# A change to a kernel

A Trainium2 kernel in Tile. Each change is traced through the code before it is run; then its result is given, and at the end why.

## The inputs

From the reference program:

~~~python
D_MODEL = 1024
BATCH = 1
SEQ = 1024
DEPTH = 2
N_HEADS = 16
HEAD_DIM = D_MODEL // N_HEADS
HD = N_HEADS * HEAD_DIM
ROT_DIM = HEAD_DIM // 4
ROPE_THETA = 500000.0
Q_BLOCK = 128
N_KV_GROUPS = 2
HEADS_PER_GROUP = N_HEADS // N_KV_GROUPS
CMP_LEN = 32
CMP_STRIDE = 16
CMP_HIDDEN = 256
SLC_LEN = 64
SLC_TOPK = 16
WIN = 512
D_FF = 2816
CONV_W = 3
N_A_LAYERS = (DEPTH + 1) // 2
N_B_LAYERS = DEPTH // 2
RMS_EPS = 1e-6
NEG = -1e30
FORCED_SCORE = 1e6
FORGET_BIAS = 3.0
kernel_name = "yoco_fox_nsa_convffn"
_drawn_inputs = setup_inputs
def setup_inputs(seed: int = 0) -> dict:
    key = jax.random.key(seed)
    ks = jax.random.split(key, 32)
    f32 = jnp.float32
    nrm = lambda k, shape, s: jax.random.normal(k, shape, f32) * s
    gain = lambda k, shape: 1.0 + 0.02 * jax.random.normal(k, shape, f32)
    D, F, G = D_MODEL, D_FF, N_KV_GROUPS
    return {
        "x": jax.random.normal(ks[0], (BATCH, SEQ, D), f32),
        "positions": jnp.broadcast_to(jnp.arange(SEQ, dtype=jnp.int32), (BATCH, SEQ)),
        "a_norm": gain(ks[1], (N_A_LAYERS, D)),
        "a_w_in": nrm(ks[2], (N_A_LAYERS, D, 3 * HD + N_HEADS), D ** -0.5),
        "a_b_f": FORGET_BIAS + 0.1 * jax.random.normal(ks[3], (N_A_LAYERS, N_HEADS), f32),
        "a_q_gain": gain(ks[4], (N_A_LAYERS, HEAD_DIM)),
        "a_k_gain": gain(ks[5], (N_A_LAYERS, HEAD_DIM)),
        "a_w_out": nrm(ks[6], (N_A_LAYERS, HD, D), HD ** -0.5),
        "kv_norm": gain(ks[7], (D,)),
        "kv_w": nrm(ks[8], (D, 6 * G * HEAD_DIM), D ** -0.5),
        "kc_pe": nrm(ks[9], (CMP_LEN, HEAD_DIM), 0.02),
        "vc_pe": nrm(ks[10], (CMP_LEN, HEAD_DIM), 0.02),
        "kc_w1": nrm(ks[11], (CMP_LEN * HEAD_DIM, CMP_HIDDEN), (CMP_LEN * HEAD_DIM) ** -0.5),
        "kc_w2": nrm(ks[12], (CMP_HIDDEN, HEAD_DIM), CMP_HIDDEN ** -0.5),
        "vc_w1": nrm(ks[13], (CMP_LEN * HEAD_DIM, CMP_HIDDEN), (CMP_LEN * HEAD_DIM) ** -0.5),
        "vc_w2": nrm(ks[14], (CMP_HIDDEN, HEAD_DIM), CMP_HIDDEN ** -0.5),
        "kc_gain": gain(ks[15], (HEAD_DIM,)),
        "ks_gain": gain(ks[16], (HEAD_DIM,)),
        "kw_gain": gain(ks[17], (HEAD_DIM,)),
        "b_norm": gain(ks[18], (N_B_LAYERS, D)),
        "b_w_in": nrm(ks[19], (N_B_LAYERS, D, HD + 3 * N_HEADS), D ** -0.5),
        "b_b_gate": nrm(ks[20], (N_B_LAYERS, 3 * N_HEADS), 0.01),
        "b_q_gain": gain(ks[21], (N_B_LAYERS, HEAD_DIM)),
        "b_w_out": nrm(ks[22], (N_B_LAYERS, HD, D), HD ** -0.5),
        "f_norm": gain(ks[23], (DEPTH, D)),
        "f_w_up": nrm(ks[24], (DEPTH, D, 2 * F), D ** -0.5),
        "f_conv_w": nrm(ks[25], (DEPTH, CONV_W, 2 * F), CONV_W ** -0.5),
        "f_conv_b": nrm(ks[26], (DEPTH, 2 * F), 0.01),
        "f_w_down": nrm(ks[27], (DEPTH, F, D), F ** -0.5),
    }
def setup_inputs(seed=0):
    import zlib
    import numpy as np
    out = dict(_drawn_inputs(seed))
    spreads = {}
    factors = {'a_norm': 4.803,
     'a_q_gain': 8.0,
     'a_k_gain': 8.0,
     'kv_norm': 8.0,
     'kc_pe': 8.0,
     'vc_pe': 58.699,
     'kc_gain': 8.0,
     'ks_gain': 8.0,
     'kw_gain': 8.0,
     'b_norm': 8.0,
     'b_b_gate': 59.015,
     'b_q_gain': 8.0,
     'f_norm': 2.794,
     'f_conv_b': 5.599}
    for name, (base, spread) in spreads.items():
        noise = np.random.default_rng([zlib.crc32(name.encode()), seed]).standard_normal(out[name].shape)
        drawn = base * np.exp(spread * noise) if base else spread * noise
        out[name] = __import__('jax').numpy.asarray(drawn.astype(out[name].dtype))
    for name, factor in factors.items():
        out[name] = (out[name] * factor).astype(out[name].dtype)
    return out
~~~

## The kernel

This version passes the check below. Parts that the changes do not touch are left out, as marked.

~~~python
# ... lines 1 to 3 stand in the diff
from concourse import mybir
FT = mybir.dt.float32
FR = mybir.dt.float32r
BF = mybir.dt.bfloat16
I32 = mybir.dt.int32
AF = mybir.ActivationFunctionType
OP = mybir.AluOpType
AX = mybir.AxisListType
PSUM = bass.MemoryType.PSUM
DRAM = bass.MemoryType.DRAM
P = 128
T = 1024
D = 1024
NT = T // P
ND = D // P
H = 16
HD = 64
G = 2
F = 2816
# ... lines 23 to 25 left out
NCMP = (T - 32) // 16 + 1
ROPE_INV = [1.0, 0.1939227432012558, 0.03760603070259094, 0.007292664609849453, 0.0014142135623842478,
            0.00027424818836152554, 5.3182957344688475e-05, 1.0313385246263351e-05]
LOG1P = [1.0, -0.49999889731407166, 0.33329665660858154, -0.24951167404651642, 0.19661018252372742,
         -0.15263274312019348, 0.10532950609922409, -0.05626952648162842, 0.019487686455249786,
         -0.0031639994122087955]
C1, C2, C3 = 6.28125, 0.0019350051879882812, 3.0199159819e-7
MAGIC = 12582912.0
PI = 3.1415925
# ... lines 35 to 40 stand in the diff
    def __init__(self, tc, A):
        self.tc, self.nc, self.A = tc, tc.nc, A
    def pool(self, name, bufs=1, side=None, space=None):
        kw = {"space": space} if space is not None else {}
        if space is not DRAM:
            kw["reuse_waits"] = "tile"
        return self.tc.tile_pool(name=name, bufs=bufs, side=side, **kw)
    def mm3(self, out, a, b, start, stop):
        mm = self.nc.tensor.matmul
        mm(out, a[0], b[0], start=start, stop=False)
        mm(out, a[0], b[1], start=False, stop=False)
        mm(out, a[1], b[0], start=False, stop=stop)
    def split(self, src, hi, lo, lo_eng=None):
        nc = self.nc
        nc.scalar.copy(hi, src)
        (lo_eng or nc.vector).tensor_tensor(lo, src, f32(hi), op=OP.subtract)
    def pcopy(self, out, src):
        self.nc.gpsimd.tensor_scalar(out, src, 1.0, 0.0, op0=OP.mult, op1=OP.add)
    def rstd(self, pool, ss, n, inv, p=P):
# ... lines 60 to 64 left out
        nc.vector.tensor_scalar(v, ss, inv, EPS, op0=OP.mult, op1=OP.add)
# ... lines 66 to 69 left out
        nc.vector.tensor_scalar(t, t, -0.5, 1.5, op0=OP.mult, op1=OP.add)
        nc.vector.tensor_mul(r, y, t)
        return r
    def consts(self, cp, tp, pp):
# ... lines 74 to 76 left out
        self.ident = cp.tile([P, P], FT, name="ident")
        nc.vector.tensor_scalar(self.ident, io, 0.0, None, op0=OP.is_equal)
        self.identb = cp.tile([P, P], BF, name="identb")
        nc.vector.tensor_scalar(self.identb, io, 0.0, None, op0=OP.is_equal)
# ... lines 81 to 87 left out
        self.mask_c = cp.tile([P, nb], BF, name="mask_c")
        nc.vector.tensor_scalar(self.mask_c, io[:, :nb], 0.0, NEG, op0=OP.is_gt, op1=OP.mult)
    def exp_tables(self, after):
        with self.tc.issue_after(after.ins):
            self.nc.scalar.preload_act_table_set("natural_log_exp_and_others")
    def zeros(self, cp):
# ... lines 94 to 97 left out
        self.zero = cp.tile([P, 1], FT, name="zero")
        nc.vector.memset(self.zero, 0.0)
    def bcast(self, pool, ap, n, name):
        t = pool.tile([P, n], FT, name=name)
        self.nc.sync.dma_start(t, ap[None, :].to_broadcast([P, n]))
# ... lines 103 to 107 left out
        ps = pp.tile([P, 512], FT, name="ps_t", tag="ps_t")
# ... lines 109 to 114 left out
        return [p.tile(shape, FR, name=f"{name}_{x}", tag=f"w{tag}_{x}") for x in "hl"]
    def wraw(self, shape):
        return self.wp.tile(shape, FT, name="w_raw", tag="w_raw")
    def wblock(self, lp, parts, engines=None):
# ... lines 119 to 121 left out
        for c in range(4):
# ... lines 123 to 125 left out
            for src, c0, m, g in parts:
# ... lines 127 to 129 left out
                for k in range(2 if g is not None else 0):
                    gc = g[:, 2 * c + k:2 * c + k + 1]
# ... lines 132 to 143 left out
    def norm_T(self, sp, pp, src, i, xT, gain=None, tag="nt_xg", bufs=2, wide=False):
        nc = self.nc
        xg = sp.tile([P, D], FT, name="nt_xg", tag=tag, bufs=bufs)
        ss = sp.tile([P, 1], FT, name="nt_ss", bufs=2)
        nc.scalar.activation(xg, src, AF.Square, accum_out=ss)
# ... lines 149 to 154 left out
    def T_split(self, pp, xg, xT, i, wide=False):
        nc = self.nc
        n = 8 if wide else 4
        for c in range(0, 8, n):
            if wide:
                ps = pp.tile([P, T], FT, name="ps_u", tag="ps_u").rearrange("p (k t) -> p k t", t=P)
            else:
                ps = pp.tile([P, 512], FT, name="ps_t", tag="ps_t").rearrange("p (k t) -> p k t", t=P)
            for k in range(n):
                nc.tensor.transpose(ps[:, k], xg[:, (c + k) * P:(c + k + 1) * P], self.ident)
            self.split(ps, xT[0][:, c:c + n, i * P:(i + 1) * P], xT[1][:, c:c + n, i * P:(i + 1) * P])
    def fox_in(self, xT, qT, kT, vS, extras):
        nc, A = self.nc, self.A
        w_in = A["a_w_in"][0]
        with self.pool("fi_s", 2) as sp, self.pool("fi_w", 3) as wp, \
# ... lines 170 to 179 left out
            def gate():
# ... lines 181 to 189 left out
                    ps = pm.tile([P, 512], FT, name="ps_m")
# ... lines 191 to 221 left out
                ps = pp.tile([P, 4, P], FT, name="ps_t", tag="ps_t")
# ... lines 223 to 235 left out
            def finish(kind, half, i, ps):
# ... lines 237 to 242 left out
                nc.scalar.copy(v[:, :, :HD], p3)
                nc.vector.tensor_tensor(v[:, :, HD:], p3, f32(v[:, :, :HD]), op=OP.subtract)
# ... lines 245 to 248 left out
            for n, b in enumerate(order):
                wt = self.wblock(wp, [(w_in, b * 512, 512, None)])
                kind, half = divmod(b, 2)
                if n == 0:
                    self.norm_T(sp, pp, x0, 0, xT, gain, "big", 5)
                for i in range(NT):
                    if n == 0 and i + 1 < NT:
                        self.norm_T(sp, pp, x_tile(i + 1), i + 1, xT, gain, "big", 5)
                    ps = pm.tile([P, 512], FT, name="ps_m")
# ... lines 258 to 261 left out
                if n == 1:
                    gate()
                if n == 2:
                    extras(sp, pp)
            if todo:
                todo()
    def head_norm(self, sp, ps, o, n):
        nc = self.nc
        nc.scalar.activation(o, ps, AF.Square)
        ss = sp.tile([P, n], FT, name="hn_ss")
        nc.vector.tensor_reduce(ss, o, axis=AX.X, op=OP.add)
        r = self.rstd(sp, ss, n, 1.0 / HD)
        nc.vector.tensor_tensor(o, ps, r[:, :, None].to_broadcast([P, n, HD]), op=OP.mult)
    def attn_pools(self, es, tbufs):
        en = es.enter_context
        self.ap_p = en(self.pool("at_p", 2))
        self.ap_t = en(self.pool("at_t", tbufs))
        self.ap_o = en(self.pool("at_o", 2))
        self.ap_f = en(self.pool("at_f", 1))
        self.ps_s = en(self.pool("at_ps", 2, space=PSUM))
        self.ps_t = en(self.pool("at_pt", 3, space=PSUM))
        self.ps_v = en(self.pool("at_pv", 1, space=PSUM))
        self.tick, self.due, self.fillers = 0, [], []
    def later(self, n, fn):
        self.due.append((self.tick + n, fn))
    def step(self):
        self.tick += 1
        while True:
            k = next((k for k, d in enumerate(self.due) if d[0] <= self.tick), None)
            if k is None:
                break
            self.due.pop(k)[1]()
        if self.tick % self.every == 0:
            self.fill()
    def fill(self):
        while self.fillers:
            try:
                next(self.fillers[0])
# ... lines 300 to 327 stand in the diff
        for r, b in enumerate(blocks):
            nc.tensor.transpose(ps[:, r * P:(r + 1) * P], b, self.ident)
        ph = self.ap_t.tile([P, 512], FR, name="ph")
        pl = self.ap_t.tile([P, 512], FR, name="pl")
        self.split(ps[:, :n], ph[:, :n], pl[:, :n])
        def product():
# ... lines 334 to 339 stand in the diff
        def pv():
            if not box:
# ... lines 342 to 372 stand in the diff
        for t in self.qbs:
            self.pcopy(t[HD:66, :], self.one[HD:66, :].to_broadcast([2, 512]))
        self.loaded = 0
    def fox_load(self, qT, kT, vS, h, g):
        nc, hp = self.nc, self.hp
        p, a = divmod(h, 2)
        n = 512 * (g + 1)
        qa = hp.tile([P, 512], FR, name="qa")
        ka = hp.tile([P, T], FR, name="ka")
        kb = hp.tile([66, T], FR, name="kb")
# ... lines 383 to 385 left out
        ql = slice(512 * g, 512 * (g + 1))
        ld = nc.sync.dma_start
        ld(f32(qa), qT[p, a, :, ql])
# ... lines 389 to 393 left out
        return qa, qb, ka, kb, v
    def fox_attn(self, qT, kT, vS, o_dram, wo_steps, early):
        nc = self.nc
        wo_steps = list(wo_steps)
        with ExitStack() as es:
            self.attn_pools(es, 4)
# ... lines 400 to 407 stand in the diff
                    n = (i + 1) * P
                    ps = self.ps_s.tile([P, T], FT, name="ps_s", tag="ps_s")
                    ql = slice(r * P, (r + 1) * P)
                    for lo in range(0, n, 512):
                        cl = slice(lo, min(n, lo + 512))
                        last = cl.stop == n
                        nc.tensor.matmul(ps[:, cl], qa[:, ql], ka[:, cl], start=True, stop=False)
                        nc.tensor.matmul(ps[:, cl], qb[:, ql], kb[:, cl], start=False, stop=not last)
# ... lines 416 to 437 stand in the diff
            def units():
                seq = [(h, g) for g in range(2) for h in range(H)]
                args = (qT, kT, vS)
                nxt = [self.fox_load(*args, *seq[0]), self.fox_load(*args, *seq[1])]
                for n, (h, g) in enumerate(seq):
                    yield unit(h, g, nxt.pop(0))
                    if n + 2 < len(seq):
# ... lines 445 to 451 stand in the diff
        for k in range(8):
            p = self.wp if k < 3 else lp
            tiles.append([p.tile([P, D], FR, name=f"wo_{x}", tag=f"wg_{x}" if k < 3 else f"wo{k}_{x}") for x in "hl"])
        def piece(k):
            r = self.wraw([P, D])
# ... lines 457 to 467 stand in the diff
            ps = pm.tile([P, 512], FT, name="ps_m", tag=mtag)
            for k in range(8):
                self.mm3(ps, (oh[:, k], ol[:, k]), (wo[k][0][:, cl], wo[k][1][:, cl]), k == 0, k == 7)
                if k == 7:
                    sink(ps, cl)
                if k % size == size - 1:
                    yield
    def early_tile(self, i, wo, src, res, h_dram):
        nc = self.nc
        def run():
            x = self.wraw([P, D])
            nc.sync.dma_start(x, res(i))
            def sink(ps, cl):
# ... lines 481 to 493 stand in the diff
        with self.pool("op_s", 2) as sp, self.pool("op_pt", 3, space=PSUM) as pp, self.pool("op_pm", 4, space=PSUM) as pm:
            gain = sp.tile([P, D], FT, name="gain_f", bufs=1)
            nc.sync.dma_start(gain, gain_ap[None, :].to_broadcast([P, D]))
            norms = list(range(NT))
            def norm():
                i = norms.pop(0)
                if i < done:
                    nc.sync.dma_start(h[:, i], h_dram[i])
                self.norm_T(sp, pp, h[:, i], i, xT, gain, bufs=2)
            def tile(i):
# ... lines 504 to 510 stand in the diff
                    next(g)
                if n + 1 < len(gens):
                    next(gens[n + 1])
                if norms[0] < done + n:
                    norm()
                for _ in g:
                    pass
            while norms:
                norm()
    def ffn(self, layer, xT, h, conv, out=None, tail=None):
# ... lines 521 to 524 left out
        with self.pool("ff_w", 3) as wp, self.pool("ff_a", 3) as ap, self.pool("ff_pu", 3, space=PSUM) as pu, \
                self.pool("ff_pd", 2, space=PSUM) as pd:
            def up(f):
                accs = []
                ws = []
                for s in range(2):
                    w = self.wraw([P, ND, P])
                    c0 = s * F + f * P
                    nc.sync.dma_start(w, w_up[:, c0:c0 + P].rearrange("(k p) f -> p k f", p=P))
                    wh, wl = self.wtile(0, None, [P, ND, P], "wu")
                    self.split(w, wh, wl, nc.gpsimd)
                    ws.append((wh, wl, pu.tile([P, T], FT, name="ps_u", tag="ps_u")))
                order = [(s, n) for s in range(2) for n in range(2)]
                if f == 0:
                    order.sort(key=lambda x: x[1])
                for s, n in order:
                    wh, wl, ps = ws[s]
                    cl = slice(n * 512, (n + 1) * 512)
                    for k in range(ND):
                        self.mm3(ps[:, cl], (wh[:, k], wl[:, k]), (xT[0][:, k, cl], xT[1][:, k, cl]), k == 0, k == ND - 1)
# ... lines 545 to 547 left out
                    acc = ap.tile([P, T], FT, name="acc", tag="acc", bufs=4)
                    nc.scalar.activation(acc, ps, AF.Identity, bias=cb[:, c:c + 1], scale=cw[2][:, c:c + 1])
                    for j, sh in ((1, 1), (0, 2)):
                        nc.vector.scalar_tensor_tensor(acc[:, sh:], ps[:, :T - sh], cw[j][:, c:c + 1], acc[:, sh:],
                                                       op0=OP.mult, op1=OP.add)
                    accs.append(acc)
# ... lines 554 to 556 left out
                gh = ap.tile([P, T], FR, name="gh")
                gl = ap.tile([P, T], FR, name="gl")
                self.split(ga, gh, gl)
# ... lines 560 to 563 left out
                self.split(w, wh, wl, nc.gpsimd)
                return (gh, gl), (wh, wl)
            def down(ch, last):
                for i in range(NT):
                    tl = slice(i * P, (i + 1) * P)
                    for c in range(2):
                        cl = slice(c * 512, (c + 1) * 512)
                        ps = pd.tile([P, 512], FT, name="ps_d")
                        for n, (g, w) in enumerate(ch):
                            self.mm3(ps, (g[0][:, tl], g[1][:, tl]), (w[0][:, cl], w[1][:, cl]), n == 0, n == len(ch) - 1)
# ... lines 574 to 588 left out
    def conv_params(self, cp, tp, pp, layer):
        A = self.A
# ... lines 591 to 599 left out
        ps = pp.tile([P, 512], FT, name="ps_t", tag="ps_t")
# ... lines 601 to 630 left out
    def rope_sin(self):
        self.rope = self.turns
        for t in self.turns:
            with self.tc.issue_after(self.silu.ins):
                last = self.nc.scalar.activation(t, t, AF.Sin)
        self.exp_tables(last)
    def rotate(self, sp, x, i, n, p=P, turn=None):
# ... lines 638 to 649 left out
    def head_norm_p(self, sp, ps, o, n, gain, p):
        nc = self.nc
        nc.scalar.activation(o, ps, AF.Square)
        ss = sp.tile([P, n], FT, name=f"hn_ss{n}")[:p]
        nc.vector.tensor_reduce(ss, o, axis=AX.X, op=OP.add)
# ... lines 655 to 658 left out
    def nsa_in(self, h_done, xT, kv, q_dram):
        nc, A = self.nc, self.A
        kv_w, w_in = A["kv_w"], A["b_w_in"][0]
        with self.pool("ni_c", 1) as cc, self.pool("ni_w", 2) as wp, self.pool("ni_s", 2) as sp, \
# ... lines 663 to 674 left out
            R = {c: cc.tile([P, 2 * T], FT, name=f"R_{c}") for c in ("kc", "vc")}
            def product(i, wt):
                ps = pm.tile([P, 512], FT, name="ps_m")
                self.wproduct(ps, xT, i, wt)
                return ps
            def split_k(src, br, i):
                tl = slice(i * P, (i + 1) * P)
                ps = pt.tile([P, 512], FT, name="ps_t", tag="ps_t")
                nc.tensor.transpose(ps[:, :P], src, self.ident)
                for g in range(G):
                    rows = slice(g * HD, (g + 1) * HD)
# ... lines 686 to 690 left out
            def split_v(ps, br, i):
                v = kv["v"][br]
                src = ps.rearrange("p (g d) -> p g d", d=HD)
# ... lines 694 to 707 left out
            for i in range(NT):
# ... lines 709 to 716 left out
                def turn(i, raw):
                    pr = pt.tile([P, 2, P], FT, name="ps_t", tag="ps_t")
                    for c in range(2):
                        nc.tensor.transpose(pr[:, c], raw[:, c * P:(c + 1) * P], self.ident)
                    for c, n in enumerate(("kc", "vc")):
                        for g in range(G):
                            rows = slice(g * HD, (g + 1) * HD)
                            t0 = g * T + i * P
# ... lines 725 to 742 left out
            for m, (t, x) in enumerate(((1, 0), (0, 1), (1, 1), (0, 0))):
                src = self.rope[t][:, :NT]
# ... lines 745 to 757 left out
                spill(q, i, b, pt.tile([P, 4, P], FT, name="ps_t", tag="ps_t"),
                      *(sp.tile([P, 4, P], FR, name=f"sp_{x}", bufs=1) for x in "hl"))
            def spill_later(q, i, b):
                four = lambda t: t.rearrange("p (r t) -> p r t", t=P)
                spill(q, i, b, four(self.ps_t.tile([P, 512], FT, name="ps_t", tag="ps_t")),
                      *(four(self.ap_t.tile([P, 512], FR, name=n)) for n in ("ph", "pl")))
                yield
            spills = []
            for b in range(2):
                wq = self.wblock(wp, [(w_in, b * 512, 512, g_b)])
                for n, i in enumerate(ORDER):
# ... lines 769 to 774 left out
                    last = b == 1 and n >= NT - LATE
# ... lines 776 to 790 left out
    def compress_steps(self, kv, sp, wp, cc, pt, pc, pe, R, gain):
        nc, A = self.nc, self.A
        M = 127
        nets = []
        st = {}
        for c in ("kc", "vc"):
            w1, w2 = A[f"{c}_w1"], A[f"{c}_w2"]
            def prep(m4, c=c, w1=w1):
# ... lines 799 to 801 left out
                self.split(w, wh, wl, nc.gpsimd)
                bh = sp.tile([P, 4, P], FR, name="b_h", tag="b_h", bufs=1)
                bl = sp.tile([P, 4, P], FR, name="b_l", tag="b_l", bufs=1)
                for k in range(4):
                    m = 4 * m4 + k
                    src = R[c][:, 2 * m:2 * m + 16 * (M - 1) + 1:16]
                    nc.scalar.activation(bh[:, k, :M], src, AF.Identity, bias=pe[c][:, m:m + 1])
                    nc.vector.scalar_tensor_tensor(bl[:, k, :M], src, pe[c][:, m:m + 1], f32(bh[:, k, :M]),
                                                   op0=OP.add, op1=OP.subtract)
                st[c, m4] = wh, wl, bh, bl
            def first(m4, c=c):
# ... lines 813 to 815 left out
                for k in range(4):
                    m = 4 * m4 + k
                    self.mm3(st[c][:M], (bh[:, k, :M], bl[:, k, :M]), (wh[:, k], wl[:, k]), m == 0, m == 15)
            def gelu(c=c):
# ... lines 820 to 822 left out
                nc.scalar.copy(y, ps)
                nc.vector.tensor_tensor(u, y, y, op=OP.mult)
                nc.vector.tensor_scalar(u, u, 0.044715, 1.0, op0=OP.mult, op1=OP.add)
# ... lines 826 to 828 left out
                nc.vector.tensor_scalar(u, u, 1.0, None, op0=OP.add)
                nc.vector.reciprocal(u, u)
                nc.vector.tensor_tensor(y, y, u, op=OP.mult)
                st[c, "y"] = y
            def turn_y(c=c, w2=w2):
                y = st[c, "y"]
                pr = pt.tile([P, 2, P], FT, name="ps_t", tag="ps_t")
                for k in range(2):
                    nc.tensor.transpose(pr[:, k, :M], y[:, k * P:(k + 1) * P], self.ident[:M, :M])
                yh = sp.tile([P, 2, P], FR, name="y_h", tag="b_h", bufs=1)
                yl = sp.tile([P, 2, P], FR, name="y_l", tag="b_l", bufs=1)
                self.split(pr[:, :, :M], yh[:, :, :M], yl[:, :, :M])
# ... lines 841 to 844 left out
                self.split(w, wh, wl)
                st[c, "o"] = yh, yl, wh, wl
            def second(c=c):
                yh, yl, wh, wl = st[c, "o"]
                po = pc.tile([P, 256], FT, name="ps_c")
                for k in range(2):
                    self.mm3(po[:M, :HD], (yh[:, k, :M], yl[:, k, :M]), (wh[:, k], wl[:, k]), k == 0, k == 1)
                if c == "kc":
                    kn = sp.tile([P, 1, HD], FT, name="kc_n", bufs=1)
                    self.head_norm_p(sp, po[:M, None, :HD], kn[:M], 1, gain[:M, None, :], M)
                    self.rotate(sp, kn[:M], NT, 1, M)
# ... lines 856 to 869 stand in the diff
            ps = pt.tile([P, 512], FT, name="ps_t", tag="ps_t")
            nc.tensor.transpose(ps[:HD, :M], kn[:M, 0, :], self.ident[:M, :M])
            kh, kl = kv["kc"]
            self.pcopy(kh[:, P - 1:], self.zero)
            self.pcopy(kl[:, P - 1:], self.zero)
            nc.scalar.copy(kh[:HD, :M], ps[:HD, :M])
            nc.vector.tensor_tensor(kl[:HD, :M], ps[:HD, :M], f32(kh[:HD, :M]), op=OP.subtract)
            self.pcopy(kh[HD:, :M], f32(kh[:HD, :M]))
            self.pcopy(kl[HD:, :M], f32(kl[:HD, :M]))
        def chain(*fs):
            return lambda: [f() for f in fs]
        part = lambda f, m: lambda: f(m)
        (p0, f0, g0, t0, s0), (p1, f1, g1, t1, s1) = nets
        return [part(p0, 0), *[chain(part(f0, m), part(p0, m + 1)) for m in range(3)], chain(part(f0, 3), g0), t0, s0,
                part(p1, 0), chain(keys, part(f1, 0), part(p1, 1)), *[chain(part(f1, m), part(p1, m + 1)) for m in (1, 2)],
                chain(part(f1, 3), g1), t1, s1]
    def nsa_attn(self, kv, q_dram, wo_steps, early, spills):
        nc = self.nc
        wo_steps = list(wo_steps)
        with ExitStack() as es:
            qp = es.enter_context(self.pool("na_q", 2))
            self.attn_pools(es, 3)
            self.fillers += spills
            gate = kv["gate"]
            def load(i, g):
# ... lines 895 to 907 stand in the diff
                def row(r):
                    hq = qa[:, 4 * b + r, :]
                    ps = self.ps_s.tile([P, 2, 512], FT, name="ps_s", tag="ps_s")
                    pt = pr[r] = self.ap_p.tile([P, T if br == 0 else 640], FT, name=f"pt{br}", bufs=4)
                    for x, (lo, hi) in enumerate(zip(cut[:-1], cut[1:])):
                        w = hi - lo
                        cl = slice(j0 * P + lo, j0 * P + hi)
                        first, last = edge and lo == 0, hi == n
                        nc.tensor.matmul(ps[:, x, :w], hq, kh[:, cl], start=True, stop=False)
                        nc.tensor.matmul(ps[:, x, :w], hq, kl[:, cl], start=False, stop=not (first or last))
                        if first:
                            nc.tensor.matmul(ps[:, x, :P], self.identb, self.mask_e, start=False, stop=True)
                        if last:
                            nc.tensor.matmul(ps[:, x, w - P:w], self.identb, self.mask_d, start=False, stop=True)
                    if len(cut) == 2:
                        src, dst = ps[:, 0, :n], pt[:, :n]
                    elif br:
# ... lines 925 to 946 stand in the diff
                    kh, kl = kv["kc"]
                    c0 = 8 * (NT - 1 - i)
                    mask_c = self.mask_c[:, c0:c0 + HD]
                    nc.tensor.matmul(ps, self.identb, mask_c[:, None, :].to_broadcast([P, 8, HD]), start=True, stop=False)
                    cl = slice(g * HD, (g + 1) * HD)
                    for r in range(8):
                        hq = qa[:, r, :]
                        nc.tensor.matmul(ps[:, r], hq, kh[:, cl], start=False, stop=False)
                        nc.tensor.matmul(ps[:, r], hq, kl[:, cl], start=False, stop=r == 7)
# ... lines 956 to 987 stand in the diff
                nxt = load(*seq[0])
# ... lines 989 to 1009 stand in the diff
        A, nc = self.A, self.nc
        with self.pool("const", 1) as cp, self.pool("dram", 1, space=DRAM) as dp, self.pool("w", 3) as self.wp:
# ... lines 1012 to 1018 stand in the diff
            def extras(sp, pp):
                self.rope_tables(cp, sp, pp)
                conv.extend(self.conv_params(cp, sp, pp, l) for l in range(2))
                col = lambda ap, k, name: self.columns(cp, sp, pp, ap, k, name)
                self.kv_cols = (col(A["kv_norm"], ND, "g_kv"), col(A["b_norm"][0], ND, "g_b"),
                                {c: col(A[f"{c}_pe"].rearrange("l d -> (l d)"), 16, f"pe_{c}") for c in ("kc", "vc")})
            heads, x_pool, h_pool, wo_pool = (ExitStack() for _ in range(4))
# ... lines 1026 to 1030 left out
            self.fox_in([xp.tile([P, ND, T], FR, name=f"xT{n}") for n in range(2)], qT, kT, vS, extras)
            x_pool.close()
            res = lambda i: A["x"][0, i * P:(i + 1) * P, :]
            wo, steps = self.wout_tiles(wo_pool.enter_context(self.pool("wo_a", 1)), A["a_w_out"][0])
            early = [self.early_tile(i, wo, self.from_dram(o_dram, i, lambda: self.ap_f), res, h_dram[0]) for i in range(4)]
            self.fox_attn(qT, kT, vS, o_dram, steps, early)
# ... lines 1037 to 1039 left out
            xT = [xp.tile([P, ND, T], FR, name=f"xT{n}") for n in range(2)]
            h = hp.tile([P, NT, D], FT, name="h")
            self.out_rest(wo, o_dram, res, h_dram[0], 4, h, A["f_norm"][0], xT)
            wo_pool.close()
            def tail(i, sp, pp):
# ... lines 1045 to 1047 left out
                if i:
                    self.norm_T(sp, pp, h[:, i - 1], i - 1, xT, None, "acc", 4, True)
                if i == NT - 1:
                    self.norm_T(sp, pp, h[:, i], i, xT, None, "acc", 4, True)
            self.ffn(0, xT, h, conv[0], None, tail)
            h_pool.close()
            with self.pool("kv", 1) as kp:
                kv = self.kv_tiles(kp)
                spills = self.nsa_in(None, xT, kv, q_dram)
                x_pool.close()
                wo, steps = self.wout_tiles(wo_pool.enter_context(self.pool("wo_b", 1, side="right")), A["b_w_out"][0])
                res = lambda i: h_dram[1][i]
                early = lambda i, o: self.early_tile(i, wo, lambda: o, res, h_dram[2])
                self.nsa_attn(kv, q_dram, steps, early, spills)
            with self.pool("xt_b", 1) as xp, self.pool("h_b", 1) as hp:
                xT = [xp.tile([P, ND, T], FR, name=f"xT{n}") for n in range(2)]
                h = hp.tile([P, NT, D], FT, name="h")
                self.out_rest(wo, None, res, h_dram[2], NT, h, A["f_norm"][1], xT)
# ... lines 1066 to 1070 left out
def kernel(**inputs):
    import numpy as np
    import concourse.bacc as bacc
    import concourse.tile as tile
    from concourse.bass_utils import run_bass_kernel_spmd
# ... lines 1076 to 1086 left out
~~~

## The check

Each version is built for the chip and then run in the instruction-level simulator with its race detector on. The run must end, and the outputs must be finite and agree with the reference within bounds. A version can fail by a data race, a semaphore race, a deadlock, NaN or inf, wrong values, a read of memory that it has not written, or a refusal by the build. The simulator fills memory that was never written with NaN and refuses most reads of bytes that still belong to an earlier tile. Tile gives a tile its slot at its first write; tiles of one tag take their slots in the order in which the code first writes them, while other ready work may be reordered; a deadlock over slots is found when the kernel is built.

## Change 1, to the kernel above

~~~diff
--- before.py
+++ after.py
@@ -1,3 +1,4 @@
+import heapq
 import math
 from contextlib import ExitStack
 import concourse.bass as bass
@@ -35,6 +36,8 @@
 LATE = 2
 ORDER = [7, 6, 5, 4, 3, 2, 1, 0]
 EVERY = 2
+FEVERY = 5
+LAG = 3
 def f32(ap):
     return ap.bitcast(FT)
 class Trunk:
@@ -300,28 +303,38 @@
                 return
             except StopIteration:
                 self.fillers.pop(0)
-    def pipeline(self, units, every):
+    def pipeline(self, units, every, lag):
         self.every = every
-        prev = []
-        for rows, steps in units:
-            ev = [((n + 0.5) / len(rows), 0, f) for n, f in enumerate(rows)]
-            ev += [((n + 0.5) / len(prev), 1, f) for n, f in enumerate(prev)]
-            for _, _, f in sorted(ev, key=lambda e: e[:2]):
-                f()
+        queue = []
+        def run(until):
+            while queue and (until is None or queue[0][0] < until):
+                heapq.heappop(queue)[-1]()
                 self.step()
-            prev = steps
-        for f in prev:
-            f()
-            self.step()
+        count = 0
+        for u, (rows, steps) in enumerate(units):
+            run(u)
+            back = lag / (len(rows) + len(steps))
+            for t0, fs in ((u, rows), (u + 1 + back, steps)):
+                for n, f in enumerate(fs):
+                    heapq.heappush(queue, (t0 + (n + 0.5) / len(fs), count, f))
+                    count += 1
+        run(None)
         while self.due:
             self.step()
         while self.fillers:
             self.fill()
-    def softmax_row(self, src, dst, nm, ss):
+    def softmax_row(self, src, dst, nm, ss, rs, gate=None):
         nc = self.nc
         nc.vector.tensor_reduce(nm, src, axis=AX.XY if len(src.shape) == 3 else AX.X, op=OP.max, negate=True)
         self.later(1, lambda: nc.scalar.activation(dst, src, AF.Exp, bias=nm, accum_out=ss))
-    def key_step(self, blocks, v, pv, c0, first, last):
+        def norm():
+            nc.vector.reciprocal(rs, ss)
+            if gate is None:
+                nc.gpsimd.tensor_scalar(dst, dst, rs, None, op0=OP.mult)
+            else:
+                nc.gpsimd.tensor_scalar(dst, dst, rs, gate, op0=OP.mult, op1=OP.mult)
+        self.later(2, norm)
+    def key_step(self, blocks, v, pv, c0, first, last, then=None):
         nc = self.nc
         n = len(blocks) * P
         ps = self.ps_t.tile([P, 512], FT, name="ps_t", tag="ps_t")
@@ -334,6 +347,8 @@
             out = pv()[:, c0:c0 + n]
             nc.tensor.matmul(out, v, ph[:, :n], start=first, stop=False)
             nc.tensor.matmul(out, v, pl[:, :n], start=False, stop=last)
+            if then:
+                then()
         self.later(2, product)
     def new_pv(self):
         box = []
@@ -342,31 +357,10 @@
                 box.append(self.ps_v.tile([P, 512], FT, name="pv"))
             return box[0]
         return pv
-    def natural(self, pv, use):
-        nc = self.nc
-        def evac():
-            ov = self.ap_o.tile([P, 512], FT, name="ov")
-            nc.scalar.copy(ov, pv())
-            def back():
-                ps = self.ps_t.tile([P, 512], FT, name="ps_t", tag="ps_t").rearrange("p (r q) -> p r q", q=P)
-                for r in range(4):
-                    nc.tensor.transpose(ps[:, r], ov[:, r * P:(r + 1) * P], self.ident)
-                use(ps)
-            self.later(1, back)
-        self.later(3, evac)
-    def joined(self, ps, ss, gate, out):
-        nc = self.nc
-        t = self.ap_o.tile([P, 4, HD], FT, name="ot")
-        nc.scalar.copy(t, ps[:, :, HD:])
-        after = nc.vector.tensor_tensor(t, ps[:, :, :HD], t, op=OP.add)
-        rs = self.ap_o.tile([P, 4], FT, name="rs")
-        with self.tc.issue_after(after.ins):
-            nc.vector.reciprocal(rs, ss)
-            if gate is not None:
-                nc.vector.tensor_tensor(rs, rs, gate, op=OP.mult)
-        out = t if out is None else out
-        nc.gpsimd.tensor_tensor(out, t, rs[:, :, None].to_broadcast([P, 4, HD]), op=OP.mult)
-        return out
+    def join(self, out, pv, a):
+        own, other = slice(a * HD, (a + 1) * HD), slice((1 - a) * HD, (2 - a) * HD)
+        self.nc.scalar.copy(out[own], pv[other])
+        self.nc.vector.tensor_tensor(out[own], pv[own], out[own], op=OP.add)
     def fox_heads(self, p):
         self.hp = p
         self.qbs = [p.tile([66, 512], FR, name=f"qb{n}", bufs=1) for n in range(3)]
@@ -400,8 +394,8 @@
             outs = {}
             def unit(h, g, hd):
                 qa, qb, ka, kb, v = hd
-                ss = self.ap_o.tile([P, 4], FT, name="ss", bufs=4)
-                nm = self.ap_o.tile([P, 4], FT, name="nm", bufs=4)
+                p, a = divmod(h, 2)
+                nm, ss, rs = (self.ap_o.tile([P, 4], FT, name=n, bufs=4) for n in ("nm", "ss", "rs"))
                 pr = [None] * 4
                 def row(r):
                     i = 4 * g + r
@@ -416,22 +410,21 @@
                         if last:
                             nc.tensor.matmul(ps[:, n - P:n], self.identb, self.mask_d, start=False, stop=True)
                     pr[r] = self.ap_p.tile([P, (5 + r) * P], FT, name=f"pt{r}")
-                    self.softmax_row(ps[:, :n], pr[r][:, :n], nm[:, r:r + 1], ss[:, r:r + 1])
+                    c = slice(r, r + 1)
+                    self.softmax_row(ps[:, :n], pr[r][:, :n], nm[:, c], ss[:, c], rs[:, c])
                 pv = self.new_pv()
                 nj = 4 * g + 4
                 def key(j):
                     r0 = max(0, j - 4 * g)
                     self.key_step([pr[r][:, j * P:(j + 1) * P] for r in range(r0, 4)], v[:, j, :], pv, r0 * P, j == 0, j == nj - 1)
                     if j == nj - 1:
-                        self.natural(pv, use)
-                def use(ps):
-                    p, a = divmod(h, 2)
+                        self.later(3, evac)
+                def evac():
                     if a == 0:
-                        outs[g] = self.ap_o.tile([P, 4, P], FT, name="oo")
-                    o = outs[g]
-                    self.joined(ps, ss, None, o[:, :, a * HD:(a + 1) * HD])
+                        outs[g] = self.ap_o.tile([P, 512], FT, name="oo")
+                    self.join(outs[g], pv(), a)
                     if a == 1:
-                        nc.sync.dma_start(o_dram[p, g * 512:(g + 1) * 512, :].rearrange("(r t) d -> t r d", t=P), o)
+                        nc.sync.dma_start(o_dram[p, :, g * 512:(g + 1) * 512], outs[g])
                     if h == H - 1 and g == 0:
                         self.fillers += early
                 return [lambda r=r: row(r) for r in range(4)], [lambda j=j: key(j) for j in range(nj)]
@@ -445,7 +438,7 @@
                         nxt.append(self.fox_load(*args, *seq[n + 2]))
                     if n >= 6 and wo_steps:
                         wo_steps.pop(0)()
-            self.pipeline(units(), 5)
+            self.pipeline(units(), FEVERY, LAG)
     def wout_tiles(self, lp, w):
         nc = self.nc
         tiles = []
@@ -457,11 +450,8 @@
             nc.sync.dma_start(r, w[k * P:(k + 1) * P, :])
             self.split(r, *tiles[k], nc.gpsimd)
         return tiles, [lambda k=k: piece(k) for k in range(8)]
-    def out_tile(self, wo, src, sp, pp, pm, sink, size=2, mtag="ps_t"):
-        o = src()
-        oh = sp.tile([P, 8, P], FR, name="oh")
-        ol = sp.tile([P, 8, P], FR, name="ol")
-        self.T_split(pp, o, (oh, ol), 0)
+    def out_tile(self, wo, src, pm, sink, size=2, mtag="ps_t"):
+        oh, ol = src()
         yield
         for c in range(2):
             cl = slice(c * 512, (c + 1) * 512)
@@ -481,13 +471,16 @@
                 nc.vector.tensor_tensor(x[:, cl], ps, x[:, cl], op=OP.add)
                 if cl.stop == D:
                     nc.sync.dma_start(h_dram[i], x)
-            yield from self.out_tile(wo, src, self.ap_f, self.ps_t, self.ps_t, sink)
+            yield from self.out_tile(wo, src, self.ps_t, sink)
         return run()
     def from_dram(self, o_dram, i, sp):
         def src():
-            o = sp().tile([P, 8, P], FT, name="o_in", tag="nt_xg")
-            self.nc.sync.dma_start(o, o_dram[:, i * P:(i + 1) * P, :].rearrange("a t d -> t a d"))
-            return o.rearrange("p a d -> p (a d)")
+            p = sp()
+            o = p.tile([P, 8, P], FT, name="o_in", tag="nt_xg")
+            self.nc.sync.dma_start(o, o_dram[:, :, i * P:(i + 1) * P].rearrange("a p t -> p a t"))
+            oh, ol = (p.tile([P, 8, P], FR, name=f"o{x}") for x in "hl")
+            self.split(o, oh, ol)
+            return oh, ol
         return src
     def out_rest(self, wo, o_dram, res, h_dram, done, h, gain_ap, xT):
         nc = self.nc
@@ -504,7 +497,7 @@
                 nc.sync.dma_start(h[:, i], res(i))
                 def sink(ps, cl):
                     nc.vector.tensor_tensor(h[:, i, cl], ps, h[:, i, cl], op=OP.add)
-                return self.out_tile(wo, self.from_dram(o_dram, i, lambda: sp), sp, pp, pm, sink, 8, "ps_m")
+                return self.out_tile(wo, self.from_dram(o_dram, i, lambda: sp), pm, sink, 8, "ps_m")
             gens = [tile(i) for i in range(done, NT)]
             for n, g in enumerate(gens):
                 if n == 0:
@@ -856,14 +849,13 @@
                     st["kn"] = kn
                 else:
                     for g in range(G):
-                        vh, vl = kv["vc"][g]
-                        self.pcopy(vh, self.zero.to_broadcast([P, P]))
-                        self.pcopy(vl, self.zero.to_broadcast([P, P]))
+                        v = kv["vc"][g]
+                        self.pcopy(v, self.zero.to_broadcast([P, P]))
                         src = po[g * HD:g * HD + NCMP, :HD]
                         for a in range(2):
-                            rows, cols = slice(a * HD, a * HD + NCMP), slice(a * HD, (a + 1) * HD)
-                            nc.scalar.copy(vh[rows, cols], src)
-                            nc.vector.tensor_tensor(vl[rows, cols], src, f32(vh[rows, cols]), op=OP.subtract)
+                            rows = slice(a * HD, a * HD + NCMP)
+                            nc.scalar.copy(v[rows, :HD], src)
+                            nc.vector.tensor_tensor(v[rows, HD:], src, f32(v[rows, :HD]), op=OP.subtract)
             nets.append((prep, first, gelu, turn_y, second))
         def keys():
             kn = st["kn"]
@@ -895,13 +887,12 @@
                 qa = qp.tile([P, 8, P], FR, name="qa")
                 nc.sync.dma_start(f32(qa), q_dram[i, g].rearrange("x d h t -> (x d) h t"))
                 return qa
-            def unit(i, g, b, br, qa, o):
+            def unit(i, g, b, br, qa, pv, o, cmp):
                 j0 = max(0, i - 4) if br else 0
                 n = (i + 1 - j0) * P
                 kh, kl = kv["k"][br][g]
                 v = kv["v"][br]
-                ss = self.ap_o.tile([P, 4], FT, name="ss", bufs=4)
-                nm = self.ap_o.tile([P, 4], FT, name="nm", bufs=4)
+                nm, ss, rs = (self.ap_o.tile([P, 4], FT, name=m, bufs=4) for m in ("nm", "ss", "rs"))
                 edge = br and i >= 4
                 cut = [0, n] if n <= 512 else [0, n // 2, n] if br else [0, 512, n]
                 pr = [None] * 4
@@ -925,22 +916,34 @@
                         src, dst = ps[:, :, :n // 2], pt[:, :n].rearrange("p (x w) -> p x w", x=2)
                     else:
                         src, dst = ps.rearrange("p x w -> p (x w)")[:, :n], pt[:, :n]
-                    self.softmax_row(src, dst, nm[:, r:r + 1], ss[:, r:r + 1])
-                pv = self.new_pv()
+                    c = slice(r, r + 1)
+                    gc = (1 + br) * H + 8 * g + 4 * b + r
+                    self.softmax_row(src, dst, nm[:, c], ss[:, c], rs[:, c], gate[:, i, gc:gc + 1])
+                def compressed():
+                    ph, pl = cmp
+                    out = pv().rearrange("p (r a q) -> p r a q", a=2, q=P)
+                    for a in range(2):
+                        rows = slice(a * HD, (a + 1) * HD)
+                        for t in (ph, pl):
+                            nc.tensor.matmul(out[:, :, a], kv["vc"][g][rows], t[rows, 2 * b:2 * b + 2, :], start=False, stop=False)
                 def key(j):
                     c = (j - j0) * P
-                    self.key_step([pr[r][:, c:c + P] for r in range(4)], v[:, j, g, :], pv, 0, j == j0, j == i)
-                    if j == i:
-                        self.natural(pv, use)
-                def use(ps):
-                    gc = (1 + br) * H + 8 * g + 4 * b
-                    oc = o[:, 8 * g + 4 * b:8 * g + 4 * b + 4, :]
-                    t = self.joined(ps, ss, gate[:, i, gc:gc + 4], None)
-                    nc.gpsimd.tensor_tensor(oc, oc, t, op=OP.add)
-                    if (g, b, br) == (1, 1, 1):
-                        self.fillers.append(early(i, o.rearrange("p h d -> p (h d)")))
+                    self.key_step([pr[r][:, c:c + P] for r in range(4)], v[:, j, g, :], pv, 0, (br, j) == (0, 0), br == 1 and j == i,
+                                  compressed if (br, j) == (0, 0) else None)
+                    if br and j == i:
+                        self.later(3, evac)
+                def evac():
+                    t = self.ap_o.tile([P, 2, P], FT, name="ot")
+                    ps = pv().rearrange("p (r a q) -> p r a q", a=2, q=P)
+                    for a in range(2):
+                        self.join(t, ps[:, :, a], a)
+                    pairs = slice(4 * g + 2 * b, 4 * g + 2 * b + 2)
+                    self.pcopy(o[0][:, pairs], t)
+                    nc.gpsimd.tensor_tensor(o[1][:, pairs], t, f32(o[0][:, pairs]), op=OP.subtract)
+                    if (g, b) == (1, 1):
+                        self.fillers.append(early(i, o))
                 return [lambda r=r: row(r) for r in range(4)], [lambda j=j: key(j) for j in range(j0, i + 1)]
-            def cmp_unit(i, g, qa, o):
+            def cmp_unit(i, g, qa, cmp):
                 box = {}
                 def row():
                     ps = self.ps_s.tile([P, 2, 512], FT, name="ps_s", tag="ps_s")[:, 0].rearrange("p (r k) -> p r k", k=HD)
@@ -956,32 +959,27 @@
                     nm = self.ap_o.tile([P, 8], FT, name="nmc")
                     nc.vector.tensor_reduce(nm, ps, axis=AX.X, op=OP.max)
                     e = box["e"] = self.ap_o.tile([P, 8, HD], FT, name="ec", bufs=1)
-                    nc.vector.tensor_tensor(e, ps, nm[:, :, None].to_broadcast([P, 8, HD]), op=OP.subtract)
-                    def rest():
+                    wide = [P, 8, HD]
+                    nc.vector.tensor_tensor(e, ps, nm[:, :, None].to_broadcast(wide), op=OP.subtract)
+                    def exp():
                         nc.scalar.activation(e, e, AF.Exp)
                         if i == 0:
-                            nc.vector.scalar_tensor_tensor(e, mask_c[:, None, :].to_broadcast([P, 8, HD]), 0.0, e,
-                                                           op0=OP.is_equal, op1=OP.mult)
-                    self.later(1, rest)
+                            nc.vector.scalar_tensor_tensor(e, mask_c[:, None, :].to_broadcast(wide), 0.0, e, op0=OP.is_equal, op1=OP.mult)
+                    def norm():
+                        sc = self.ap_o.tile([P, 8], FT, name="sc")
+                        nc.vector.tensor_reduce(sc, e, axis=AX.X, op=OP.add)
+                        nc.vector.tensor_scalar(sc, sc, 1.0, None, op0=OP.max)
+                        nc.vector.reciprocal(sc, sc)
+                        nc.vector.tensor_tensor(sc, sc, gate[:, i, 8 * g:8 * g + 8], op=OP.mult)
+                        nc.gpsimd.tensor_tensor(e, e, sc[:, :, None].to_broadcast(wide), op=OP.mult)
+                    self.later(1, exp)
+                    self.later(2, norm)
                 def key():
                     e = box["e"]
-                    ps = self.ps_t.tile([P, 512], FT, name="ps_t", tag="ps_t")
+                    ps = self.ps_t.tile([P, 512], FT, name="ps_t", tag="ps_t").rearrange("p (r q) -> p r q", q=P)
                     for r in range(4):
-                        nc.tensor.transpose(ps[:, r * P:(r + 1) * P], e[:, 2 * r:2 * r + 2, :].rearrange("p a d -> p (a d)"), self.ident)
-                    ph = self.ap_t.tile([P, 512], FR, name="ph")
-                    pl = self.ap_t.tile([P, 512], FR, name="pl")
-                    self.split(ps, ph, pl)
-                    sc = self.ap_o.tile([P, 8], FT, name="sc")
-                    nc.vector.tensor_reduce(sc, e, axis=AX.X, op=OP.add)
-                    nc.vector.tensor_scalar(sc, sc, 1.0, None, op0=OP.max)
-                    nc.vector.reciprocal(sc, sc)
-                    nc.vector.tensor_tensor(sc, sc, gate[:, i, 8 * g:8 * g + 8], op=OP.mult)
-                    self.later(2, lambda: self.mm3(pv(), kv["vc"][g], (ph, pl), True, True))
-                    def use(ps):
-                        nc.vector.tensor_tensor(o[:, 8 * g:8 * g + 8, :], ps.rearrange("p r (a d) -> p (r a) d", d=HD),
-                                                sc[:, :, None].to_broadcast([P, 8, HD]), op=OP.mult)
-                    self.natural(pv, use)
-                pv = self.new_pv()
+                        nc.tensor.transpose(ps[:, r], e[:, 2 * r:2 * r + 2, :].rearrange("p a d -> p (a d)"), self.ident)
+                    self.split(ps, *cmp)
                 return [row], [key]
             def units():
                 seq = [(i, g) for i in ORDER for g in range(G)]
@@ -989,21 +987,23 @@
                 for n, (i, g) in enumerate(seq):
                     qa = nxt
                     if g == 0:
-                        o = self.ap_o.tile([P, H, HD], FT, name="o_n")
-                    yield cmp_unit(i, g, qa, o)
+                        o = [self.ap_o.tile([P, 8, P], FR, name=f"o_{x}") for x in "hl"]
+                    cmp = [self.ap_o.tile([P, 4, P], FR, name=f"c_{x}", bufs=1) for x in "hl"]
+                    yield cmp_unit(i, g, qa, cmp)
                     if n + 1 < len(seq):
                         nxt = load(*seq[n + 1])
                     for b in range(2):
+                        pv = self.new_pv()
                         for br in range(2):
-                            yield unit(i, g, b, br, qa, o)
+                            yield unit(i, g, b, br, qa, pv, o, cmp)
                         for _ in wo_steps[:2]:
                             wo_steps.pop(0)()
-            self.pipeline(units(), EVERY)
+            self.pipeline(units(), EVERY, LAG)
     def kv_tiles(self, p):
         kv = {"k": [[[p.tile([P, T], FR, name=f"k{br}{g}{x}") for x in "hl"] for g in range(G)] for br in range(2)]}
         kv["v"] = [p.tile([P, NT, G, P], FR, name=f"v{br}") for br in range(2)]
         kv["kc"] = [p.tile([P, P], FR, name=f"kc{x}") for x in "hl"]
-        kv["vc"] = [[p.tile([P, P], FR, name=f"vc{g}{x}") for x in "hl"] for g in range(G)]
+        kv["vc"] = [p.tile([P, P], FR, name=f"vc{g}") for g in range(G)]
         kv["gate"] = p.tile([P, NT, 3 * H], FT, name="gate")
         return kv
     def build(self, out):
@@ -1012,7 +1012,7 @@
             qT = dp.tile([8, 2, 2 * HD, T], FT, name="s_q")
             kT = dp.tile([8, 2, 2 * HD + 2, T], FT, name="s_k")
             vS = dp.tile([T, H, P], FT, name="s_v")
-            o_dram = dp.tile([8, T, P], FT, name="s_o")
+            o_dram = dp.tile([8, P, T], FT, name="s_o")
             q_dram = dp.tile([NT, G, 2, HD, 8, P], FT, name="s_qb")
             h_dram = [dp.tile([NT, P, D], FT, name=f"s_h{n}") for n in range(3)]
             conv = []
~~~

### Trace

1. The hunks in order.
   - Constants: `heapq` is imported; `FEVERY = 5` and `LAG = 3` are added.
   - `pipeline`: a heap of timed events replaces the merge of rows with the previous unit's steps.
   - `softmax_row`: gains `rs` and `gate`, and a `norm` on VectorE and GpSimd that scales `dst` (SBUF) two ticks later.
   - `key_step`: gains `then`, called after the PV matmuls.
   - `natural` and `joined` go; `join` adds the two 64-partition halves of the `pv` bank.
   - Fox: tags `nm`, `ss`, `rs`; `oo` becomes [P, 512]; `o_dram` becomes [8, P, T].
   - `out_tile` and `from_dram`: the transposed layout is loaded and split into `oh`, `ol`.
   - `vc`: one tile per group, hi in columns :64 and lo in 64:.
   - NSA `unit`: one `pv` for both branches plus the compressed product; outputs go to `o_h`, `o_l`.
   - `cmp_unit`: normalises `e` and splits its transpose into the caller's `cmp` tiles `c_h`, `c_l` (`bufs=1`).

2. Heap times. For unit u, rows stand at u + (n+0.5)/len(rows) and steps at u + 1 + back + (n+0.5)/len(steps), with `back = lag / (len(rows) + len(steps))`. Fox with g=0: 4 rows, 4 steps, back 0.375, steps at u+1.5 to u+2.25. Fox with g=1: 8 steps, back 0.25, steps at u+1.3125 to u+2.1875.

3. Is fox `norm` issued before a key reads `pr`? Row 3 of unit 0 runs at 0.875 at tick k, and the step to k+1 issues the Exp. The row at 1.125 follows, and the step to k+2 issues `norm`. The first key is at 1.5. For the later units more events lie between, so this closes.

4. Does the single `pv` slot hold over units? The last key at tick k queues `product` for k+2 and then `evac` for k+3. The next unit's first key comes at k+1 or later, so its product is due at k+3 at the earliest, and it stands behind `evac` in `due`. At the g switch the last g=0 key is at u+2.25 and the first g=1 key at u+2.3125, so the order is kept. `pv()` makes the new tile only in the later product. Closed.

5. Fox `pt{r}` with two slots: unit u+2 needs slot r at u+2.125 + r/4. With g=1 the last key of unit u, at u+2.1875, reads only r=3, since r0 = max(0, 7-4). pt3 is wanted again only at 2.875. Closed.

6. Layout of the fox output. `join` writes rows a*64 onward of `outs[g]` as ScalarE copy of `pv[other]`, then VectorE adds `pv[own]` in place: one PSUM input and one SBUF input, which is legal by the one-PSUM-input rule of the Trainium skill's PSUM page. v's hi and lo halves must swap with a for the halves to match. The store `o_dram[p, :, g*512:...]` and the load `o_dram[:, :, i*P:...]` rearranged to `p a t` agree: [P, 8, P].

7. `vc` operands. `kv["vc"][g][rows]` is [64, 128] and `t[rows, 2*b:2*b+2, :]` is [64, 2, 128], both starting on the same partition. The output `out[:, :, a]` is [128, 2, 128] within one bank. The first key's matmul has start=True over all 512 columns, and `compressed` follows with start=False, so the accumulation is sound. The tile is zeroed by `pcopy` before the copies fill rows.

8. Now NSA order. `units()` yields `cmp_unit` as u=0, then (b=0, br=0) as u=1, (b=0, br=1) as u=2, and so on; `ORDER` begins with i=7. `cmp_unit` returns `[row], [key]`, so its back is 3/(1+1) = 1.5. Its row is at 0.5 and its key at 0 + 1 + 1.5 + 0.5 = 3.0. That key is the only writer of `c_h`, `c_l`: `self.split(ps, *cmp)`.

9. The reader. Unit u=1 with i=7 has 4 rows and 8 steps, back 0.25, and its first key at 1 + 1 + 0.25 + 0.0625 = 2.3125. That key passes `compressed` as `then`, since (br, j) == (0, 0), and the product is due two ticks later. Is 3.0 reached before that?
   Unit 2 rows are at 2.125, 2.375, 2.625, 2.875; unit 1 keys are at 2.3125, 2.4375, 2.5625 and onward. The key at 2.3125 runs at tick k. After its step the tick is k+1; the row at 2.375 runs and its step makes k+2, which runs `product` and then `compressed`. The heap still holds the cmp key at 3.0.

10. Could `run(u)` bring the cmp key forward? `run(3)` takes only times below 3, so 3.0 waits until `run(4)`. The events at 2.3125 and 2.375 are both popped in `run(3)`. The cmp key is therefore traced about nine events after `compressed`.

11. Does anything else write `c_h`, `c_l` first? They are made by `cmp = [self.ap_o.tile([P, 4, P], FR, name=f"c_{x}", bufs=1) ...]` and passed only to `cmp_unit` and `unit`; `row` writes `e`, not them. The matmul `nc.tensor.matmul(out[:, :, a], kv["vc"][g][rows], t[rows, ...])` thus reads a tile that no instruction has yet written. Tile draws dependencies in trace order, so a later write cannot be turned into the producer of this read; at most it is ordered after it. The tile also has no slot before its first write.

12. Is it only the first trip? At i=1, unit u=1 has 2 steps, back 0.5, first key 2.75; the row at 2.875 brings the product before 3.0. At i=0, back is 0.6 and the key is at 3.1, after 3.0, so only the last trip is in order. From i=7 to i=1 the read comes first, for both groups.

13. Remaining places. NSA `norm` against keys: the last row of unit u=1 is at 1.875, its Exp follows at once, the row at 2.125 brings `norm`, and the key is at 2.3125; closed. In unit br=0 the last key at u+2.1875 precedes the first br=1 key at u+2 + 0.333 + 0.1, so the start and stop order holds. The row at u+2.125 asks for `pt0` slots that the key at u+2.1875 still reads, but that transpose needs no result of the waiting Exp; no cycle is seen there. `o_h` and `o_l` are written by `evac` before `early` is queued.

14. Weighing. The fox half closes. The NSA half meets, on its first unit and on every schedule, a read of `c_h`, `c_l` before any write, because the lag of 3 is divided by only 2 events in `cmp_unit`. It should surface as a read of memory never written or still owned by an earlier tile. NaN spreading from the same bytes is the next likeliest face of the fault, and a refusal by the build over the slotless tile is less likely.

Verdict before the run: it reads memory that it has not written, or goes out of bounds (chance of passing: 4 in 100).

### Result

The version read memory that it had not written, or went out of bounds.

~~~text
RuntimeError: Attempt to read data for sbuf tensor c_h_14752 (id: 2170) accessed memory that's potentially conflicting with
  - xT0_6999 (line 1040, 
~~~

## Trying a fix

Steps 8 to 12 found this. The message, cut after `line 1040,`, has `c_h_14752` read while its bytes may still belong to `xT0_6999`. The repair must put the `cmp_unit` key before `compressed`; capping `back` cures all trips and leaves other units unchanged.

~~~diff
--- before.py
+++ after.py
@@ -314,5 +314,5 @@
         for u, (rows, steps) in enumerate(units):
             run(u)
-            back = lag / (len(rows) + len(steps))
+            back = min(lag / (len(rows) + len(steps)), 0.6)
             for t0, fs in ((u, rows), (u + 1 + back, steps)):
                 for n, f in enumerate(fs):
~~~

The `cmp_unit` key moves from u+3 to u+2.1, while the earliest attention key that carries `compressed` stands at u+2.3125. `norm` on `e` is still traced first. The other units' `back` is at most 0.6 and keeps its value. The next write of `c_h` comes after the last `compressed` of the group. Slot order or values in the joined path could still hide a second fault, but the recount finds none. Chance of passing: 84 in 100.

The patched version failed with a data race.

~~~text
PsumBankConflict: PSUM bank conflict (core 0): PE WRITE(pv_14909) and the earlier PE WRITE(pv_14909) both use PSUM bank 7, partitions 0-31, and nothing orders them: the earlier instruction is PE instruction #7754 and engine PE is only synchronized with PE instructions through #7744. PSUM collision: two Tensor Engine matmuls from different row tiles (stationary operands at SBUF partitions 0 and 64, tiling mode 64x128) write the same PSUM bank quadrant (partitions 0-127 and 0-127) without ordering. The PE array runs different row tiles of one tiling mode concurrently; on trn2 this is NRT error 1004 (PSUM_COLLISION) at 4 or more fp32 columns per matmul and silently wrong sums at 1-2 columns. Order the two with a semaphore wait, or put them on different banks. (neuron-cc's scheduler fences such pairs, in a pass concourse does not run; Tile serializes the accesses to each PSUM bank.)
[cut]
~~~

### A second try, on top of the first

The first fault is gone: no read of `c_h` is reported, and the run now reaches a second fault that it hid. Bank 7, partitions 0-31, takes two PE writes of `pv_14909`, ordered only through #7744 when #7754 writes. `compressed` issues them: for a=0 the stationary `kv["vc"][g][rows]` starts at partition 0, for a=1 at 64, each 64 rows deep, and both write all 128 partitions of one `pv` bank. The line of change 1 that takes `[rows]` set it off; the old `mm3` used all 128 rows. The Trainium skill's PSUM page says that row tiles must not write one bank and quadrant together. The repair must keep one row tile: a 128-row stationary per `a`, zero outside its half. A second bank would cost PSUM and the shared accumulation. The message is cut at its end.

~~~diff
--- before.py
+++ after.py
@@ -850,8 +850,9 @@
                 else:
                     for g in range(G):
-                        v = kv["vc"][g]
-                        self.pcopy(v, self.zero.to_broadcast([P, P]))
+                        for v in kv["vc"][g]:
+                            self.pcopy(v, self.zero.to_broadcast([P, P]))
                         src = po[g * HD:g * HD + NCMP, :HD]
                         for a in range(2):
+                            v = kv["vc"][g][a]
                             rows = slice(a * HD, a * HD + NCMP)
                             nc.scalar.copy(v[rows, :HD], src)
@@ -924,7 +925,6 @@
                     out = pv().rearrange("p (r a q) -> p r a q", a=2, q=P)
                     for a in range(2):
-                        rows = slice(a * HD, (a + 1) * HD)
                         for t in (ph, pl):
-                            nc.tensor.matmul(out[:, :, a], kv["vc"][g][rows], t[rows, 2 * b:2 * b + 2, :], start=False, stop=False)
+                            nc.tensor.matmul(out[:, :, a], kv["vc"][g][a], t[:, 2 * b:2 * b + 2, :], start=False, stop=False)
                 def key(j):
                     c = (j - j0) * P
@@ -1004,5 +1004,5 @@
         kv["v"] = [p.tile([P, NT, G, P], FR, name=f"v{br}") for br in range(2)]
         kv["kc"] = [p.tile([P, P], FR, name=f"kc{x}") for x in "hl"]
-        kv["vc"] = [p.tile([P, P], FR, name=f"vc{g}") for g in range(G)]
+        kv["vc"] = [[p.tile([P, P], FR, name=f"vc{g}{a}") for a in range(2)] for g in range(G)]
         kv["gate"] = p.tile([P, NT, 3 * H], FT, name="gate")
         return kv
~~~

All compressed products now use rows 0 to 127, the row tile of the attention products on the same bank. The foreign half of `t` holds finite weights and meets zeros, so the sums are unchanged. Two more [128, 128] tiles cost 1 KiB per partition, restoring the four tiles held before change 1; SBUF space is the main new risk. Wrong values, never yet compared in this version, remain possible. Chance of passing: 84 in 100.

The patched version passed the check.

The run confirms that both faults are gone and that the outputs agree with the reference; it was in the simulator, not on a chip. The patch cures both. The cap was tested alone only for the first fault, the three `vc` hunks only together. Given up are part of the compressed key's lag, the 64-row tiling and two more tiles' space. Try 2's "when #7754 writes" misreads the message: #7754 is "the earlier instruction". Its "must keep one row tile" is too strict: by the message, a semaphore wait between the two writes would also do.

## Why change 1 failed

The first rule is the check's stated one: most reads of bytes that still belong to an earlier tile are refused, and this one was. Before the change, the compressed `key` wrote `ph` and `pl` itself before it queued the product, so no heap time could part the two.

By the code a chip would be harmed too: TensorE would multiply stale bytes into `pv` for b = 0 (not run).

The second rule is on the PSUM page of the Trainium skill: matmuls from different row tiles may not write one bank and quadrant at the same time. Queue order does not keep them apart, and Tile adds nothing beyond it. Before the change, `vh` and `vl` held both diagonal blocks in one 128-row stationary, so the compressed products never left the full row tile.

The trace in hindsight. Steps 8 to 11 decided the first failure, with the right cause. Step 10's "about nine events after `compressed`" is one too many: after the step at 2.375 come seven events, from 2.4375 to 2.9375, and the cmp key is the eighth.

Step 7 had the second fault in view. It noted 64-row operands and one bank, yet concluded "so the accumulation is sound" from the start flags alone; the run after the first try refused those writes.

Step 6's claim that v's hi and lo halves "must swap with a" is false: `join` adds `pv[own]` and `pv[other]`, so the sum is the same whichever half holds hi, and the printed `vc` lines put hi in `:HD` for both values of a.

Step 13's "no cycle is seen" rests on inspection. `join` and the other units' timings are kept in the patched version, which settles them for the simulator only.

To carry over. When a scheduler's delay is divided by a unit's own event count, compute the time of the shortest producer unit's write and of its consumer's first read with real numbers, for every trip. When a matmul's operands are cut to some partitions, check which row tile they select and whether another row tile writes the same PSUM bank and quadrant with no wait between the two.
